# A change to a kernel

A Trainium2 kernel in raw Bass. Each change is traced through the code before it is run; then its result is given, and at the end why.

## The inputs

From the reference program:

~~~python
D_MODEL = 1024
BATCH = 1
SEQ = 512
DEPTH = 1
EPS = 1e-6
N_MOD = 6
CONV_WIDTH = D_MODEL
CONV_KERNEL = 31
MLSTM_HEADS = 4
MLSTM_HEAD_DIM = D_MODEL // MLSTM_HEADS
MLSTM_WIDTH = MLSTM_HEADS * MLSTM_HEAD_DIM
QK_CONV = 4
CHUNK = 64
D_FF = ((8 * D_MODEL + 3 * 256 - 1) // (3 * 256)) * 256
N_GLU = 2 * CONV_WIDTH
N_QK = 2 * MLSTM_WIDTH
N_V = MLSTM_WIDTH
N_O = MLSTM_WIDTH
N_IF = 2 * MLSTM_HEADS
N_MERGE = 2 * D_MODEL
N_IN = N_GLU + N_QK + N_V + N_O + N_IF + N_MERGE
IN_SPLITS = (N_GLU, N_GLU + N_QK, N_GLU + N_QK + N_V, N_GLU + N_QK + N_V + N_O,
             N_GLU + N_QK + N_V + N_O + N_IF)
F_BIAS_OFFSET = N_GLU + N_QK + N_V + N_O + MLSTM_HEADS
PLE_DIM = 256
D_MIX = D_MODEL
RET_HEADS = 4
RET_HEAD_DIM = 128
RET_WIDTH = RET_HEADS * RET_HEAD_DIM
RET_CHUNK = 128
MLA_HEADS = 8
MLA_NOPE_DIM = 64
MLA_ROPE_DIM = 32
MLA_QK_DIM = MLA_NOPE_DIM + MLA_ROPE_DIM
MLA_V_DIM = 64
MLA_WIDTH = MLA_HEADS * MLA_V_DIM
MLA_Q_LORA = 384
MLA_KV_LORA = 256
def setup_inputs(seed=0):
    out = dict(first_inputs(seed))
    for name, value in second_inputs(seed + 1).items():
        if name != "x":
            out[name + "_2"] = value
    return out
def setup_inputs(seed=0):
    import zlib
    import numpy as np
    out = dict(_drawn_inputs(seed))
    spreads = {}
    factors = {'conv_dw_b': 7.233,
     'conv_ln_b': 8.0,
     'b_conv_pw': 8.0,
     'qk_conv_b': 8.0,
     'mlstm_norm_g': 3.301,
     'mla_q_norm_2': 6.58,
     'mla_kv_norm_2': 4.16,
     'ple_norm_2': 3.585,
     'b_ple_gate_2': 8.0,
     'ret_gn_w_2': 8.0}
    for name, (base, spread) in spreads.items():
        noise = np.random.default_rng([zlib.crc32(name.encode()), seed]).standard_normal(out[name].shape)
        drawn = base * np.exp(spread * noise) if base else spread * noise
        out[name] = __import__('jax').numpy.asarray(drawn.astype(out[name].dtype))
    for name, factor in factors.items():
        out[name] = (out[name] * factor).astype(out[name].dtype)
    return out
~~~

## The kernel

This version passes the check below. Parts that the changes do not touch are left out, as marked.

~~~python
from contextlib import ExitStack
import numpy as np
import concourse.bass as bass
from concourse import mybir
ALU = mybir.AluOpType
ACT = mybir.ActivationFunctionType
AX = mybir.AxisListType
F32 = mybir.dt.float32
F32R = mybir.dt.float32r
I32 = mybir.dt.int32
D, S, T = 1024, 512, 4
NF = 2816
# ... lines 13 to 16 left out
NRAW, NSPL, NT = 4, 3, 6
# ... lines 18 to 29 left out
TWO_PI_2 = float(np.float32(int((2 * np.pi - TWO_PI_1) * 2 ** 21) / 2 ** 21))
TWO_PI_3 = float(np.float32(2 * np.pi - TWO_PI_1 - TWO_PI_2))
# ... lines 32 to 38 stand in the diff
class Ring:
    def __init__(self, first, n):
        self.free = [(first + i, ()) for i in range(n)]
    def take(self):
        return self.free.pop(0)
    def give(self, i, *labels):
        self.free.append((i, labels))
# ... lines 46 to 59 left out
    def at(self, *label):
        if not self.known:
            return None
        name, value = self.known[label]
        return self.sem(name), value
# ... lines 65 to 67 left out
    def wait_ge(self, *pairs):
        for pair in pairs:
            if pair is None:
                continue
            sem, value = pair
            if self.had.get(sem, 0) < value:
                self.had[sem] = value
                self.e.wait_ge(sem, value)
def plan():
    steps = []
    def add(name, *args):
        steps.append((name, args))
    main, misc, tmp = Ring(0, 4), Ring(4, 4), Ring(0, NT)
# ... lines 81 to 90 left out
    def fence(name):
        add("fence", name)
    units = []
    W = {"cut": 0, "used": 0, "finished": 0, "ahead": 4, "loaded": 0}
    lo_engine = ["dve"]
    def load():
# ... lines 97 to 103 stand in the diff
        was = lo_engine[0]
        lo_engine[0] = eng or was
        while W["cut"] < W["finished"] + W["ahead"] + more:
            split()
        lo_engine[0] = was
    def take(name, tile, first, size):
        units.append((name, tile, first, size))
        W["used"] += 1
        ready()
# ... lines 113 to 129 stand in the diff
            spare.pop(0)()
    def between():
        while later_ops and later_ops[0][0] <= tick[0]:
            later_ops.pop(0)[1]()
        tick[0] += 1
        step(rate[0])
# ... lines 136 to 142 left out
    def gemm(src, tile_no, kt, acts, evac):
        b, free = main.take()
        g = new_tile()
        k0 = 0
        while k0 < kt:
            kn = min(CHUNK, kt - k0)
            n = take(src, tile_no, k0 * 128, kn * 128)
            for ka in range(0, kn, 4):
                kb = min(ka + 4, kn)
                add("hl", b, acts, n, ka * 128, k0 + ka, k0 + kb, free)
                if ka == 0:
                    ready(more=1)
                if kb - ka == 4:
                    between()
            last = k0 + kn == kt
            add("lo", b, acts, n, 0, k0, k0 + kn, last, [("unit", n)] + [("tile", g)] * last)
            done()
            k0 += kn
            if k0 < kt:
                between()
        freed = evac(b, g)
        if freed is not None:
            main.give(b, *freed)
        between()
    def small(src, unit, count, kt, acts, evac):
# ... lines 168 to 183 left out
    def gemms(jobs, acts, together=2, hook=None, feed=None):
        group = []
        for src, tile_no, evac, then in jobs[:together]:
            b, free = main.take()
            group.append([b, free, take(src, tile_no, 0, 1024), new_tile(), evac, then])
        for k in range(9):
            if feed:
                feed(k)
            for b, free, n, g, _, _ in group:
                if k < 8:
                    add("hl", b, acts, n, k * 128, k, k + 1, free)
                if k:
                    add("lo", b, acts, n, (k - 1) * 128, k - 1, k, k == 8,
                        [("unit", n), ("tile", g)] if k == 8 else [])
                if k == 8:
                    done()
        if together == 2:
# ... lines 201 to 212 stand in the diff
                main.give(b, *freed)
            between()
            if then:
                then()
        for src, tile_no, evac, then in jobs[len(group):]:
            gemm(src, tile_no, 8, acts, evac)
            if then:
                then()
    def gemm_tok(src, block, kt, acts, evac):
        banks = [main.take() for _ in range(T)]
        g = new_tile()
        for k0 in range(0, kt, 2):
            n = take(src, block, k0 * 512, 1024)
            for k in range(2):
                last = k0 + k == kt - 1
# ... lines 228 to 237 left out
    class SumSq:
        def __init__(self, name):
            self.name, self.n, self.t = name, 0, None
            self.a, self.free = tmp.take()
            self.j = None
        def add(self, src, after, scale=None, eng="dve", last=False):
            if last:
                self.j, free = tmp.take()
                add("square", self.name, self.n, self.j, free, src, after, scale)
            elif self.n == 0:
                add("square", self.name, 0, self.a, self.free, src, after, scale)
                self.t = ("sq", self.name, 0)
            else:
                j, free = tmp.take()
                add("square", self.name, self.n, j, free, src, after, scale)
                add("sum", self.name, self.n, self.a, j, self.t, eng)
                self.t = ("ss", self.name, self.n)
                tmp.give(j, self.t)
            self.n += 1
            return ("sq", self.name, self.n - 1)
        def columns(self):
            b, bfree = misc.take()
            if self.name in BEFORE_LAST:
                add("columns_first", self.name, self.a, b, bfree, self.t)
                warm(*BEFORE_LAST[self.name])
                add("columns_last", self.name, self.j, b, ("sq", self.name, self.n - 1))
                tmp.give(self.j, ("cols", self.name))
            elif self.j is None:
                add("columns", self.name, self.a, b, bfree, self.t)
            else:
                add("columns_two", self.name, self.a, self.j, b, bfree, self.t, ("sq", self.name, self.n - 1))
                tmp.give(self.j, ("cols", self.name))
            tmp.give(self.a, ("cols", self.name))
            return b
# ... lines 272 to 275 left out
    def spread(name, src, after):
        b, bfree = misc.take()
        add("spread", name, src, b, bfree, after)
        return b
# ... lines 280 to 290 left out
    def rows_of(ss, width, between=(), behind=()):
# ... lines 292 to 301 left out
    def normed(name, n, b, after):
        js = [None] * n
        def first(i):
# ... lines 305 to 313 left out
    for _ in range(NRAW):
# ... lines 315 to 318 left out
    ss = SumSq("x0")
# ... lines 320 to 331 left out
    def mod_low(p):
        for z in range(2):
            add("normlo", "n1", 2 * p + z, low[p][z][0])
            tmp.give(low[p][z][0], ("hi", "n1", 2 * p + z), ("lo", "n1", 2 * p + z))
    split()
    split()
    mod_pair(0)
    mod_low(0)
# ... lines 340 to 345 stand in the diff
            if k < 4:
                mod_pair(k // 2 + 2)
# ... lines 348 to 353 left out
    def ada_more(count):
        for u in ada_left:
            nxt = u + 2 if u < 6 or 22 <= u < 30 else u + 6 if 8 <= u < 18 else None
            if nxt:
                add("ada_more", nxt)
        ada_left.clear()
        for _ in range(count):
            add("ada", ada_at[0])
            ada_left.append(ada_at[0])
            ada_at[0] += 1
    ada_at, ada_left = [0], []
    total = {}
    def conv_sum(i):
        if i == 1:
            total["j"], free = tmp.take()
            add("conv_sum", 1, total["j"], 0, 1, free)
            return
        add("conv_sum", i - 1, total["j"], None, i - 1, ())
        add("conv_sum", i, total["j"], None, i, ())
# ... lines 373 to 377 left out
        def evac(b, g):
            j, free = tmp.take()
            v, gv = pending["v"]
            add("glu", i, b, g, j, free)
            if i < 7:
                later_ops.append((tick[0] + 1, lambda: product(v, j)))
            else:
                product(v, j)
            tmp.give(j, ("conv_in", i))
            main.give(v, ("conv_in", i))
            return [("glu_gate", i)]
# ... lines 389 to 400 left out
    gemms([job for i in range(8) for job in glu(i)], "n1", 4, feed=mod_feed)
# ... lines 402 to 404 left out
    for blk in range(2):
        def evac(t, b, g):
            add("v", blk, t, b, g)
            return [("v", blk, t)]
        gemm_tok("w_v", blk, 8, "n1", evac)
    def gates(b, g):
        j, free = tmp.take()
        k, free2 = tmp.take()
        add("gates", b, g, j, free, k, free2)
        forget.extend((j, k))
# ... lines 415 to 420 stand in the diff
        yield
        add("log_forget", *forget)
        for j in forget:
            tmp.give(j, ("lf",))
        k1, free = tmp.take()
        fence("decay")
# ... lines 427 to 429 left out
            yield
        tmp.give(k1, ("decay", 3))
# ... lines 432 to 439 stand in the diff
    side.append(decays())
    fence("qk")
    xp_free = [[("zpad", 1)], [("zpad", 1)]]
    qk_used, held = [[], []], {"scored": 0}
    hm_ready = [False] * 8
    def qk_tile(h, z, i, toks, after):
        def evac(b, g):
            s = z % 2
            j, free = tmp.take()
            add("qk", h, z, i, s, b, g, j, free, xp_free[s])
            xp_free[s] = [("qk_conv", h, z, 3)]
            def silu():
                add("qk_silu", h, z, j, after)
                tmp.give(j, ("qk", h, z))
                toks.append(("qk", h, z))
            later_ops.append((tick[0] + 1, silu))
# ... lines 456 to 473 stand in the diff
            j, freej = tmp.take()
            add("score", h, k, s, b, free, j, freej, jm, jd, cb)
# ... lines 476 to 478 left out
                add("weigh", *weigh)
            weigh = (h, k, off, b, j)
# ... lines 481 to 487 stand in the diff
        held["scored"] = h + 1
        for t in range(T):
            b, free = misc.take()
# ... lines 491 to 514 stand in the diff
    def gate_mul(v, i):
        def evac(b, g):
            j, free = tmp.take()
            add("gate_mul", v, i, b, g, j, free)
# ... lines 519 to 540 stand in the diff
        add("ln_mean", b, free, i1, free1, total["j"])
        misc.give(b, ("ln_mean",))
        tmp.give(total["j"], ("ln_mm",))
        ss = SumSq("ln")
        add("ln_sub", 0, i1)
        for z in range(8):
# ... lines 547 to 572 stand in the diff
    for i in range(8):
        gemm("w_in", 40 + i, 8, "n1", gc_evac(i))
        ada_more(1)
    flush()
    fence("pw")
    def pw_evac(i):
# ... lines 579 to 590 stand in the diff
        def evac(b, g):
            add("out", i, b, g)
            ss.add(("XT", i), [("x", 1, i)], last=i == 7)
            return [("x", 1, i)]
        return evac
    gemms([("w_out", i, out_evac(i), lambda: ada_more(2 if ada_at[0] < 24 else 0)) for i in range(8)], "z", 0)
    gffn, gg = keepc(8), keepc(8)
    add("gains", gffn, gg)
    def ffn_up(which, acts, names, hook=None):
        jobs = []
        def part(i):
            pend = {}
            def keep(b, g):
                pend["j"], free = tmp.take()
                add("up_gate", which, i, b, g, pend["j"], free)
                return [("up_gate", which, i)]
            def evac(b, g):
                add("up", which, i, b, g, pend["j"])
                tmp.give(pend["j"], ("hi", f"m{which}", i), ("lo", f"m{which}", i))
                return [("up", which, i)]
# ... lines 611 to 616 stand in the diff
        gemms(jobs, acts, hook=hook)
    fence("f1")
    normed("n2", 8, rows_of(ss, D, (320,), (400, 400)), [("gffn",)])
    ffn_up(1, "n2", lambda i, z: ("w_up1", i + z * NFT))
    def rotary():
        j, free = tmp.take()
# ... lines 623 to 645 left out
        def evac(b, g):
            e = "pool" if i < 7 else "dve"
            add("down1", i, b, g, gg)
            ss1.add(("XT", i), [("x", 2, i)], eng=e)
            ss2.add(("XT", i), [("x", 2, i)], scale=("g_fin", i), eng=e)
            add("down1_lo", i, gg)
            return [("x", 2, i)]
        return evac
    side.append(rotary())
    rate[0] = 1
# ... lines 656 to 691 left out
        def evac(b, g):
            add("latent", name, i, b, g)
            ss.add((name, i), [("latent", name, i)], eng="pool")
            return [("latent", name, i)]
# ... lines 696 to 701 left out
        j, free = tmp.take()
# ... lines 703 to 707 left out
    def kr_evac(b, g):
        freed = rope_rows("kr", ("KR", 0), b, [("tile", g)])
# ... lines 710 to 713 left out
        def evac(b, g):
            j, free = tmp.take()
            k, free2 = tmp.take()
            add("rope_full", name, h, b, g, j, free, k, free2)
            tmp.give(j, (name, h))
            tmp.give(k, (name, h))
            return [("turned", name, h, 2)]
# ... lines 721 to 734 left out
    rate[0] = 0
# ... lines 736 to 756 left out
        b, free = misc.take()
# ... lines 758 to 763 left out
        b, free = misc.take()
# ... lines 765 to 789 left out
        b, free = main.take()
# ... lines 791 to 818 left out
    rate[0] = 1
# ... lines 820 to 825 left out
        def evac(b, g):
            j, free = tmp.take()
            b2, free2 = misc.take()
            add("rg", i, b, g, j, free, b2, free2)
            misc.give(b2, ("rg", i))
            tmp.give(j, ("rg", i))
            return [("rg_scaled", i)]
# ... lines 833 to 841 left out
        b, free = misc.take()
        add("mix_mla", i, b, free)
        misc.give(b, ("lo", "mix", 4 + i))
    rate[0] = 0
# ... lines 846 to 848 left out
        def evac(b, g):
            after = ss.add(("bank", b), [("tile", g)], eng="pool", last=i == 7)
            add("branch", name, i, b, after)
            return [("branch", name, i)]
        return evac
    def join_in_turn(name, b, then, later):
        def first(i):
# ... lines 856 to 859 left out
        for i in range(9):
            if i < 8:
                first(i)
            if i:
                later(i - 1)
            yield
        misc.give(b, ("join", name, 7))
# ... lines 867 to 877 stand in the diff
    for i in range(3):
        e_products[i]()
    r = root_of(ssm, D)
    for i in range(3, 5):
# ... lines 882 to 892 stand in the diff
        next(joined)
    add("warm", *late, (480, 480))
    misc.give(late[0])
    for _ in joined:
        pass
    add("e_spill")
# ... lines 899 to 913 stand in the diff
    for i in range(8):
        gemm("w_down", i, NFT, "m2", branch("FFO", i, ssf))
    fence("er")
# ... lines 917 to 923 stand in the diff
    def pg_evac(i):
        def evac(b, g):
            j, free = tmp.take()
            add("pg", i, b, g, j, free)
            tmp.give(j, ("x", 6, i))
            return [("pg_gate", i)]
# ... lines 930 to 933 left out
def program(nc, A, out, known):
    steps, units = plan()
    ctx = ExitStack()
    with ctx:
        G = Signals(lambda name: ctx.enter_context(nc.semaphore(name)), known)
        up, at = G.up, G.at
        def each(labels):
            return [at(*label) for label in labels]
# ... lines 942 to 944 left out
        P_ = [ctx.enter_context(nc.psum_tensor(f"bank{i}", [128, 512], F32)) for i in range(8)]
        o = 0
        XT = place("XT", o, [128, 8, S]); o += 16384
# ... lines 948 to 969 left out
        TMP = [place(f"tmp{i}", o + 2048 * i, [128, S]) for i in range(NT)]; o += 2048 * NT
        o += -(base + o) % 512
        B = o
# ... lines 973 to 975 left out
        CP = place("convin", B, [128, 8, 542])
# ... lines 977 to 1002 left out
        KR = place("kr", B + 59392, [128, S])
# ... lines 1004 to 1014 left out
        EE = place("ee", B + 16384, [128, 8, S])
# ... lines 1016 to 1057 left out
        def fenced(name, *engines):
            return [at("fence", name, e) for e in engines or ("PE", "ACT", "DVE", "POOL")]
        block = ctx.enter_context(nc.Block())
        newest = {}
        def follow(engine):
# ... lines 1063 to 1066 left out
            def fence(name):
                G.now["fence", name, engine] = newest[engine]
# ... lines 1069 to 1074 left out
        def _(e):
            w = Waited(e, G)
            def begin():
                for z in range(4):
                    q = slice(2 * z, 2 * z + 2)
                    e.dma_start(XT[:, q, :], A["xT"][:, q, :]).then_inc(
# ... lines 1081 to 1084 left out
                e.dma_start(C_[:], A["consts"]).then_inc(*up("d_consts", ("consts",), by=16))
            def load(n):
                name, tile, first, size = units[n]
                if n >= NRAW:
                    w.wait_ge(at("wh", n - NRAW), at("wl", n - NRAW))
                e.dma_start(raw(n), A[name][tile, :, first:first + size]).then_inc(
# ... lines 1091 to 1100 left out
            def ada_more(u):
                if u < 2:
                    w.wait_ge(*fenced("gc"))
                elif 8 <= u < 12:
                    w.wait_ge(*fenced("pw"))
                else:
                    w.wait_ge(at("ada", u - 6 if 8 <= u < 26 else u - 2))
                e.dma_start(MORE[more(u)][:], A["w_ada2"][u]).then_inc(*up(f"d_more{more(u)}", ("more", u), by=16))
# ... lines 1109 to 1141 left out
        def _(e):
            w = Waited(e, G)
            up, fence = follow("PE")
# ... lines 1145 to 1201 left out
            def spread(name, src, b, bfree, after):
                r = columns_of(src, T)
                w.wait_ge(*each(after), at("consts"), *each(bfree))
                for t in range(T):
                    m = e.matmul(P_[b][:, token(t)], r[:, t:t + 1].broadcast_to([128, 128]), IDENT, start=True, stop=True)
                m.then_inc(*up("s_rows", ("rows", name)))
# ... lines 1208 to 1215 left out
            def m_rows(h, b, free, j, freej, jd, freed):
# ... lines 1217 to 1284 left out
        def _(e):
            w = Waited(e, G)
            up, fence = follow("ACT")
            def split(n, eng):
# ... lines 1289 to 1337 left out
            def m_rows(h, b, free, j, freej, jd, freed):
                w.wait_ge(at("m_mm", h), *each(freej))
                e.activation(TMP[j][:], P_[b][:], ACT.Copy).then_inc(*up("s_weight", ("m_rows", h)))
            def score(h, k, s, b, free, j, freej, jm, jd, cb):
                w.wait_ge(at("dm", h), at("m_rows", h), at("cb"), *each(freej))
                for t in range(k, T):
                    n = sum(T - i for i in range(k)) + t - k
                    src = TMP[jd if t == k else jm][:, token(t)]
# ... lines 1346 to 1362 left out
            def gate_mul(v, i, b, g, j, free):
                w.wait_ge(at("tile", g), *each(free))
                bias = vec("b_mg", 8 + i) if v else vec("b_o", i)
                e.activation(TMP[j][:], P_[b][:], ACT.Sigmoid, bias=bias).then_inc(*up("s_gate", ("hm_gate", v, i)))
            def gc(i, b, g):
# ... lines 1368 to 1373 left out
            def ln_out(z, b):
# ... lines 1375 to 1377 left out
            def pw(i, b, g, j, free):
                w.wait_ge(at("merged_in", i), *fenced("pw"))
                e.activation(HH[:, i, :], TMP[j][:], ACT.Copy).then_inc(*up("s_cut_a", ("hi", "z", i)))
            def norm(name, i, j, free, b, after):
# ... lines 1382 to 1426 left out
            def k_copy(i, b, g):
                w.wait_ge(at("tile", g), *fenced("w2"))
# ... lines 1429 to 1453 left out
            def mix_ret():
                for h in range(4):
                    w.wait_ge(at("rg", h), *fenced("mix"))
                    e.activation(HH[:, h, :], RG[:, h, :], ACT.Copy).then_inc(*up("s_cut_a", ("hi", "mix", h)))
            def mix_mla(i, b, free):
                w.wait_ge(at("mo_tr", i))
                e.activation(HH[:, 4 + i, :], P_[b][:], ACT.Copy).then_inc(*up("s_cut_a", ("hi", "mix", 4 + i)))
# ... lines 1461 to 1464 left out
            def emb(i, b, g):
                w.wait_ge(at("tile", g), *fenced("wo"))
                e.activation(EE[:, i, :], P_[b][:], ACT.Copy).then_inc(*up("s_qkv", ("e", i)))
            def pf_hi(i):
                w.wait_ge(at("x", 4, i), *fenced("e"))
                e.activation(HH[:, i, :], XT[:, i, :], ACT.Copy, scale=vec("g_pf", i)).then_inc(
                    *up("s_cut_a", ("hi", "n4", i)))
            def x2_hi(i):
                w.wait_ge(at("x", 5, i))
                e.activation(HH[:, i, :], XT[:, i, :], ACT.Copy).then_inc(*up("s_cut_a", ("hi", "x2", i)))
# ... lines 1475 to 1486 left out
        def _(e):
            w = Waited(e, G)
            up, fence = follow("DVE")
            def split(n, eng):
# ... lines 1491 to 1494 left out
            def total(name, i, a, j, after, eng):
                if eng == "dve":
                    w.wait_ge(at("sq", name, i), at(*after))
                    e.tensor_tensor(TMP[a][:], TMP[a][:], TMP[j][:], ALU.add).then_inc(*up("s_sum", ("ss", name, i)))
            def rsqrt(name, src, v, q, r, n, scale, after):
                w.wait_ge(*each(after))
                e.tensor_scalar(sm(v, n), columns_of(src, n), scale, EPS, ALU.mult, ALU.add).then_inc(
                    *up("s_scale", ("rs1", name)))
                w.wait_ge(at("rs2", name))
                e.reciprocal(sm(r, n), sm(q, n)).then_inc(*up("s_scale", ("rs", name)))
# ... lines 1505 to 1524 left out
            def tap(i, j):
                src = CP[:, i, j:j + 512]
# ... lines 1527 to 1534 left out
            def conv_sum(i, j, first, z, free):
                a = TMP[j][:]
                w.wait_ge(at("tap", z, 30))
                if first is not None:
                    w.wait_ge(at("tap", 0, 30), *each(free))
                    ins = e.tensor_tensor(a, CO[:, 0, :], CO[:, 1, :], ALU.add)
                else:
                    w.wait_ge(at("conv_sum", z - 1))
                    ins = e.tensor_tensor(a, a, CO[:, z, :], ALU.add)
                ins.then_inc(*up("s_conv", ("conv_sum", z)))
            def v(blk, t, b, g):
                half = slice(blk * 512, (blk + 1) * 512)
                w.wait_ge(at("tile", g), at("vb"), *fenced("v"))
# ... lines 1548 to 1550 left out
            def log_forget(j, k):
                p = slice(32, 36)
                w.wait_ge(at("gate", 4), *fenced("v"))
                e.scalar_tensor_tensor(LF[:], TMP[j][p, :], 0.0, TMP[k][p, :], ALU.min, ALU.subtract).then_inc(
                    *up("s_decay", ("lf",)))
            def decay(t, k1, mus):
                q, last = token(t), slice((t + 1) * 128 - 1, (t + 1) * 128)
# ... lines 1558 to 1569 left out
                e.tensor_tensor(m1, MROW[:, last], BR[:, last], ALU.add).then_inc(*up("s_decay", ("decay", t)))
# ... lines 1571 to 1587 left out
            def qk(h, z, i, s, b, g, j, free, xp_free):
                for k in range(1, 4):
                    wt = V_[:, VEC["qk_w"] + 4 * i + k:VEC["qk_w"] + 4 * i + k + 1]
                    w.wait_ge(at("qk_conv", h, z, k - 1))
# ... lines 1592 to 1600 stand in the diff
                wide = (T - k) * 128
                w.wait_ge(at("sc_mm", h, k), at("exp", h, k))
# ... lines 1603 to 1619 left out
                e.tensor_tensor(sm(den, 4), sm(den, 4), gcol, ALU.max).then_inc(*up("s_head_d", ("h_den", h)))
# ... lines 1621 to 1623 left out
                e.tensor_tensor(sm(v2, 4), sm(r, 4), sm(r, 4), ALU.mult).then_inc(*up("s_head_d", ("h_r2", h)))
                w.wait_ge(at("h_r2", h))
                e.tensor_tensor(sm(ww, 4), sm(v2, 4), var, ALU.mult).then_inc(*up("s_head_d", ("hw", h)))
            def head_scale(h, cols, rr):
                st, ag, den, r, v2, ww, u = cols
                mean = sm(ag, 8).rearrange("p (t two) -> p t two", two=2)[:, :, 0]
                w.wait_ge(at("rs", ("head", h)))
                e.tensor_tensor(sm(u, 4), sm(r, 4), sm(rr, 4), ALU.mult).then_inc(*up("s_head_d", ("h_u", h)))
# ... lines 1632 to 1634 left out
            def gate_mul(v, i, b, g, j, free):
                w.wait_ge(at("hm_gate", v, i), at("hm", v, i))
                e.tensor_tensor(HM[:, i, :], HM[:, i, :], TMP[j][:], ALU.mult).then_inc(
                    *up("s_merge", ("hm", v + 1, i)))
# ... lines 1639 to 1641 left out
                    *up("s_norm", ("ln_sub", z)))
            def ln_out(z, b):
# ... lines 1644 to 1650 stand in the diff
                    *up("s_cut", ("lo", "a", z)))
            def pw(i, b, g, j, free):
                w.wait_ge(at("tile", g), at("gc", i), *each(free))
                e.scalar_tensor_tensor(TMP[j][:], P_[b][:], vec("b_pw", i), GC[:, i, :], ALU.add, ALU.mult).then_inc(
# ... lines 1655 to 1660 stand in the diff
            def out_(i, b, g):
                w.wait_ge(at("tile", g), at("x", 0, i), at("ada", 7))
                e.scalar_tensor_tensor(XT[:, i, :], P_[b][:], MOD[:, 16 + i:17 + i], XT[:, i, :], ALU.mult,
                                       ALU.add).then_inc(*up("s_x", ("x", 1, i)))
            def gains(gffn, gg):
# ... lines 1666 to 1670 left out
            def norm(name, i, j, free, b, after):
                if name == "n1":
                    x, col = XT[:, i, :], KEEP[:, GMIX + i:GMIX + i + 1]
                    w.wait_ge(at("rows", "x0"), at("x", 0, i), at("gmix", i // 2))
                elif name == "n2":
                    x, col = XT[:, i, :], KEEP[:, GFFN + i:GFFN + i + 1]
                    w.wait_ge(at("rows", "x1"), at("x", 1, i), *each(after))
                elif name == "cq":
                    x, col = CQ[:, i, :], vec("g_q", i)
                    w.wait_ge(at("rows", "cq"), at("latent", "CQ", i))
                else:
                    x, col = CKV[:, i, :], vec("g_kv", i)
                    w.wait_ge(at("rows", "ckv"), at("latent", "CKV", i))
# ... lines 1684 to 1686 left out
            def normlo(name, i, j):
# ... lines 1688 to 1691 left out
                if name in ("n1", "n2"):
                    shift = MOD[:, SHIFT[name] + i:SHIFT[name] + i + 1]
                    if name == "n2":
                        w.wait_ge(*fenced("f1"), at("ada", 15))
# ... lines 1696 to 1700 left out
            def up_gate(which, i, b, g, j, free):
                if which == 2:
                    w.wait_ge(at("tile", g), at("rrow", 2), *each(free))
                    e.tensor_tensor(TMP[j][:], P_[b][:], RROW[:], ALU.mult).then_inc(*up("s_ffn", ("up_gate", 2, i)))
            def up_(which, i, b, g, j):
                w.wait_ge(at("tile", g), at("up_gate", 1, i) if which == 1 else at("up_silu", i))
# ... lines 1707 to 1720 left out
            def rot_turns(z, m, j, k):
                ang, kk = TRIG[:, 2 * z, :], TMP[j][:]
                by = (2048.0, 1.0)[m]
                if m == 0:
                    w.wait_ge(at("rot_pos"), at("consts"), *fenced("rot"))
# ... lines 1726 to 1764 left out
            def down1_lo(i, gg):
                w.wait_ge(at("hi", "n3", i), *fenced("d1"))
                e.scalar_tensor_tensor(HL[:, i, :], XT[:, i, :], keep(gg + i, 1), HH[:, i, :].bitcast(F32), ALU.mult,
                                       ALU.subtract).then_inc(*up("s_cut", ("lo", "n3", i)))
            def fin_cols(r1, v, v2, b):
                w.wait_ge(at("rs", "x2"))
# ... lines 1771 to 1773 left out
            def fin_rcol(r1, r2, rcol):
                w.wait_ge(at("rs", "fin"))
                e.tensor_tensor(keep(rcol, 4), sm(r1, 4), sm(r2, 4), ALU.mult).then_inc(*up("s_scale", ("rcol",)))
            def fin_rows(b):
                w.wait_ge(at("rows", "fin"))
                e.tensor_copy(RROW[:], P_[b][:]).then_inc(*up("s_scale", ("rrow", 1)))
                w.wait_ge(at("rrow", 1), at("sin", 0), at("cos", 0))
                e.tensor_tensor(SINR, SINR, RROW[:], ALU.mult).then_inc(*up("s_scale", ("sin_r",)))
                e.tensor_tensor(COSR, COSR, RROW[:], ALU.mult).then_inc(*up("s_scale", ("trig_r",)))
            def fin_x(i, b):
                w.wait_ge(at("rows", "x2"), at("x", 2, i), at("lo", "n3", i), at("ss", "x2", 7), at("ss", "x2g", 7))
                e.scalar_tensor_tensor(XT[:, i, :], XT[:, i, :], vec("g_fin", i), P_[b][:], ALU.mult,
                                       ALU.mult).then_inc(*up("s_x", ("x", 3, i)))
            def latent(name, i, b, g):
                w.wait_ge(at("tile", g), at("rrow", 1), *fenced("w2"))
                e.tensor_tensor(TILES[name][:, i, :], P_[b][:], RROW[:], ALU.mult).then_inc(
                    *up("s_latent", ("latent", name, i)))
            def rope_rows(name, dst, b, after, j, free, k, free2):
                to = KR[64:96, :] if dst[0] == "KR" else QH[64:96, dst[1], :]
                w.wait_ge(*each(after), at("sin", 1), at("cos", 1), *each(free), *each(free2))
                w.wait_ge(*fenced("w2" if dst[0] == "KR" else "q"))
# ... lines 1795 to 1804 left out
            def rope_full(name, h, b, g, j, free, k, free2):
                w.wait_ge(at("tile", g), at("sin_r"), at("trig_r"), *each(free), *each(free2))
                e.tensor_tensor(TMP[j][:], P_[b][:], COSR, ALU.mult).then_inc(*up("s_rope", ("turned", name, h, 0)))
# ... lines 1808 to 1814 left out
            def k_rope():
                w.wait_ge(at("kr"), *fenced("w2"))
# ... lines 1817 to 1851 left out
            def ret_norm(h, b, aggs, r):
                w.wait_ge(at("rs", ("ret", h)))
# ... lines 1854 to 1858 left out
                e.tensor_tensor(TMP[j][:], P_[b][:], RROW[:], ALU.mult).then_inc(*up("s_head_d", ("rg_scaled", i)))
# ... lines 1860 to 1862 left out
            def mix_ret():
                for h in (0, 2):
                    w.wait_ge(at("hi", "mix", h))
                    e.tensor_tensor(HL[:, h, :], RG[:, h, :], HH[:, h, :].bitcast(F32), ALU.subtract).then_inc(
                        *up("s_cut", ("lo", "mix", h)))
            def mix_mla(i, b, free):
                w.wait_ge(at("hi", "mix", 4 + i))
# ... lines 1870 to 1876 left out
            def branch(name, i, b, after):
                w.wait_ge(at(*after), *fenced("wo" if name == "MIXO" else "d2"))
                e.tensor_scalar(TILES[name][:, i, :], P_[b][:], vec("g_post" if name == "MIXO" else "g_pof", i), None,
                                ALU.mult).then_inc(*up("s_branch", ("branch", name, i)))
            def join(name, i, b, j, free):
                ver = {"MIXO": 4, "FFO": 5}[name]
                w.wait_ge(at("rows", "mix" if name == "MIXO" else "ff"), at("branch", name, i), *each(free))
# ... lines 1884 to 1886 left out
                e.tensor_tensor(XT[:, i, :], XT[:, i, :], TMP[j][:], ALU.add).then_inc(*up("s_x", ("x", ver, i)))
# ... lines 1888 to 1891 left out
            def rrow2(b):
                w.wait_ge(at("rows", "x4"))
                e.tensor_copy(RROW[:], P_[b][:]).then_inc(*up("s_scale", ("rrow", 2)))
            def ecol(a, r):
                w.wait_ge(at("rs", "e"))
                e.tensor_copy(keep(a, 4), sm(r, 4)).then_inc(*up("s_scale", ("ecol",)))
            def x2_lo(i):
                if i % 3 == 0:
                    w.wait_ge(at("hi", "x2", i))
                    e.tensor_tensor(HL[:, i, :], XT[:, i, :], HH[:, i, :].bitcast(F32), ALU.subtract).then_inc(
                        *up("s_cut", ("lo", "x2", i)))
            def e_scale(b):
                w.wait_ge(at("rows", "e"), at("e_back"))
# ... lines 1905 to 1907 left out
            def pg(i, b, g, j, free):
                w.wait_ge(at("pg_gate", i), at("es", i))
                e.tensor_tensor(TMP[j][:], TMP[j][:], EE[:, i, :], ALU.mult).then_inc(*up("s_x", ("pg_mul", i)))
                w.wait_ge(at("pg_mul", i), at("x", 5, i), at("lo", "x2", i))
                e.tensor_tensor(XT[:, i, :], XT[:, i, :], TMP[j][:], ALU.add).then_inc(*up("s_x", ("x", 6, i)))
            run({"split": split, "sum": total, "rsqrt": rsqrt,
# ... lines 1914 to 1920 stand in the diff
                 "fin_x": fin_x, "latent": latent, "rope_rows": rope_rows, "kr_scale": kr_scale,
                 "rope_full": rope_full, "k_copy": k_copy, "k_rope": k_rope, "mla_score": mla_score,
                 "mla_out": mla_out, "ret_score": ret_score, "ret_stats": ret_stats, "ret_norm": ret_norm, "rg": rg,
                 "mix_ret": mix_ret, "mix_mla": mix_mla, "p_cut": p_cut, "branch": branch, "join": join,
                 "pf_lo": pf_lo, "rrow2": rrow2, "ecol": ecol, "x2_lo": x2_lo, "e_scale": e_scale, "pg": pg,
                 "fence": fence})
        @block.gpsimd
        def _(e):
            w = Waited(e, G)
            up, fence = follow("POOL")
# ... lines 1931 to 1936 left out
            def split(n, eng):
# ... lines 1938 to 1944 left out
            def total(name, i, a, j, after, eng):
                if eng == "pool":
                    w.wait_ge(at("sq", name, i), at(*after))
                    e.tensor_tensor(TMP[a][:], TMP[a][:], TMP[j][:], ALU.add).then_inc(*up("s_sum_p", ("ss", name, i)))
            def v_begin():
                w.wait_ge(*fenced("v"))
                e.memset(XP[:, :, 0:3], 0.0).then_inc(*up("s_set", ("zpad", 1)))
                e.memset(VT[:, :, :, 256:257], 1.0).then_inc(*up("s_set", ("v_ones",)))
            def decay_begin(k1, free, mus):
                w.wait_ge(*each(free))
                e.memset(TMP[k1][0:4, 0:128], 1.0).then_inc(*up("s_set", ("one_row",)))
                w.wait_ge(*fenced("decay"))
                e.memset(KEEP[0:4, mus:mus + 1], 0.0).then_inc(*up("s_set", ("mu0",)))
            def normlo(name, i, j):
# ... lines 1959 to 1969 left out
            def rope_full(name, h, b, g, j, free, k, free2):
                to = (RQ if name == "rq" else RK)[:, h % 2, :]
                w.wait_ge(at("turned", name, h, 2), *fenced("w2"))
# ... lines 1973 to 1975 left out
            def mix_ret():
                for h in (1, 3):
                    w.wait_ge(at("hi", "mix", h))
                    e.tensor_tensor(HL[:, h, :], RG[:, h, :], HH[:, h, :].bitcast(F32), ALU.subtract).then_inc(
                        *up("s_cut_p", ("lo", "mix", h)))
            def x2_lo(i):
                if i % 3:
                    w.wait_ge(at("hi", "x2", i))
                    e.tensor_tensor(HL[:, i, :], XT[:, i, :], HH[:, i, :].bitcast(F32), ALU.subtract).then_inc(
# ... lines 1985 to 1993 left out
def _several(w, c):
    t = _tiles(w)
    n, _, k = t.shape
# ... lines 1997 to 2003 left out
def layout(x):
# ... lines 2005 to 2015 left out
    o["w_in"] = _tiles(np.concatenate([win[:, 0:4096], win[:, 5120:6144], win[:, 6152:8200]], axis=1))
# ... lines 2017 to 2021 left out
    o["w_pw"] = _tiles(x["w_conv_pw"][0])
# ... lines 2023 to 2042 left out
    parts = {
# ... lines 2044 to 2094 left out
~~~

## The check

Each version is built for the chip and then run in the instruction-level simulator with its race detector on. The run must end, and the outputs must be finite and agree with the reference within bounds. A version can fail by a data race, a semaphore race, a deadlock, NaN or inf, wrong values, a read of memory that it has not written, or a refusal by the build. The simulator fills memory that was never written with NaN and refuses most reads of bytes that still belong to an earlier tile.

## Change 1, to the kernel above

~~~diff
--- before.py
+++ after.py
@@ -32,7 +32,13 @@
 MAGIC = 12582912.0
 PI_IN = 3.14159250259
 GMIX, GFFN = 0, 72
-BY_DMA = (5, 25)
+BY_DMA = (*range(6, 25),)
+ATTEND = (3, 2, 0, 7)
+ORDER = [(0, 0), (0, 1), (0, 2), (1, 0), (0, 3), (1, 1), (1, 2), (1, 3)]
+TAPS = [[0, 0, 0, 1], [1, 1, 1, 1], [1, 1, 1, 1], [1, 1, 1, 1], [1.6, 1.6, 1.6, 1.6], [1.6, 1.6, 1.6, 1.6],
+        [1.6, 1.6, 1.6, 1.6], [1.6, 1.6, 1.6, 1.6]]
+LENT = 2
+LNORM = (4, 1, 3, 4, 1, 2)
 BEFORE_LAST = {"x1": (384,)}
 SHIFT = {"n1": 0, "n2": 24}
 SCALE = 1.0 / float(np.sqrt(96.0))
@@ -97,7 +103,7 @@
         add("load", W["loaded"])
         W["loaded"] += 1
     def split():
-        add("split", W["cut"], "dma" if BY_DMA[0] <= W["cut"] < BY_DMA[1] else lo_engine[0])
+        add("split", W["cut"], "dma" if W["cut"] in BY_DMA else lo_engine[0])
         W["cut"] += 1
         load()
     def ready(eng=None, more=0):
@@ -113,17 +119,18 @@
         return W["used"] - 1
     def done():
         W["finished"] += 1
-    side, spare, later_ops = [], [], []
+    side, tail, spare, later_ops = [], [], [], []
     rate, due, tick = [0, 0], [0.0], [0]
     def step(n=1):
         for _ in range(n):
-            while side:
-                if next(side[0], True):
-                    side.pop(0)
-                    continue
-                break
+            for line in (tail, side):
+                while line:
+                    if next(line[0], True):
+                        line.pop(0)
+                        continue
+                    break
     def flush():
-        while side:
+        while side or tail:
             step()
     def background(n):
         for _ in range(min(n, len(spare))):
@@ -201,12 +208,13 @@
             ready("dve")
         if hook:
             parts = hook()
-            next(parts)
-            src, tile_no, evac, then = jobs[together]
             held = []
-            gemm(src, tile_no, 8, acts, lambda b, g: held.append((b, g)))
-            next(parts, None)
-            group.append([held[0][0], (), None, held[0][1], evac, then])
+            for k in range(next(parts)):
+                src, tile_no, evac, then = jobs[together + k]
+                gemm(src, tile_no, 8, acts, lambda b, g: held.append((b, g)))
+                group.append([held[k][0], (), None, held[k][1], evac, then])
+                next(parts, None)
+            side.clear()
         for b, _, _, g, evac, then in group:
             freed = evac(b, g)
             if freed is not None:
@@ -340,6 +348,7 @@
     split()
     split()
     mod_pair(1)
+    main.free += [misc.take() for _ in range(LENT)]
     def mod_feed(k):
         if k % 2 == 0 and k < 6:
             mod_low(k // 2 + 1)
@@ -415,6 +424,7 @@
         return [("gate", 0), ("gate", 1)]
     forget = []
     gemm("w_if", 0, 8, "n1", gates)
+    misc.free += [main.take() for _ in range(LENT)]
     cb, gd, mus = keepc(40), keepc(16), keepc(8)
     def decays():
         yield
@@ -432,8 +442,8 @@
         for k in range(T):
             add("decay_rows", k)
             yield
-        yield
-        yield
+        for _ in range(5):
+            yield
         b, free = misc.take()
         add("decay_cols", b, free, cb, gd)
         misc.give(b, ("cb",), ("gd",))
@@ -456,18 +466,16 @@
             return [("xp", h, z)]
         return evac
     def attend(h, toks):
-        while len(toks) < 4:
-            yield
-        yield
-        yield
-        yield
         s = (h + 1) % 2
         mb, free = misc.take()
         jm, freem = tmp.take()
         jd, freed = tmp.take()
         add("m_rows", h, mb, free, jm, freem, jd, freed)
-        misc.give(mb, ("m_rows", h))
-        yield
+        misc.give(mb, ("m_rows", h), ("dm", h))
+        while len(toks) < 4:
+            yield
+        for _ in range(ATTEND[0]):
+            yield
         off, weigh = 0, None
         for k in range(T):
             b, free = misc.take()
@@ -481,7 +489,8 @@
             off += (T - k) * 128
             yield
         add("weigh", *weigh)
-        yield
+        for _ in range(ATTEND[1]):
+            yield
         tmp.give(jm, ("exp", h, 3))
         tmp.give(jd, ("exp", h, 3))
         qk_used[s] = [("sc_mm", h, 3)]
@@ -491,24 +500,28 @@
             add("vals", h, t, b, free)
             misc.give(b, ("ht", h, t))
             yield
+        tail.append(turned(h))
+    def turned(h):
+        for _ in range(ATTEND[2]):
+            yield
         cols = [scratch(24), scratch(8)] + [scratch(4) for _ in range(5)]
         add("head_norm", h, cols, gd)
         r = rsqrt(("head", h), ("small", cols[5]), 4, 1.0, [("hw", h)])
         add("head_scale", h, cols, r)
-        for _ in range(5):
+        for _ in range(ATTEND[3]):
             yield
         for d in range(2):
-            b, free = misc.take()
+            b, free = main.take()
             add("turn", h, d, b, free)
-            misc.give(b, ("hm", 0, 2 * h + d))
+            main.give(b, ("hm", 0, 2 * h + d))
             hm_ready[2 * h + d] = True
-    rate[:] = [1, 0.6]
-    for h in range(4):
+    def heads(h):
         toks = []
         while h >= 2 and held["scored"] < h - 1:
             step()
         for z in range(4):
             i = 2 * h + z % 2 + (8 if z >= 2 else 0)
+            rate[:] = [1, TAPS[h][z]]
             used = qk_used[(h + 1) % 2] + ([("decay_tr",)] if h == 1 else [])
             gemm("w_in", 16 + i, 8, "n1", qk_tile(h, z, i, toks, used))
         side.append(attend(h, toks))
@@ -519,22 +532,11 @@
             tmp.give(j, ("hm", v + 1, i))
             return [("hm_gate", v, i)]
         return evac
-    rate[:] = [1, 1.65]
-    for n, (first, i) in enumerate([(32, i) for i in range(6)] + [(48, i) for i in range(6)] +
-                                   [(32, 6), (32, 7), (48, 6), (48, 7)]):
-        while not hm_ready[i]:
-            step()
-        gemm("w_in", first + i, 8, "n1", gate_mul(0 if first == 32 else 1, i))
-    background(1000)
-    fence("gc")
-    conv_sum(7)
-    def gc_evac(i):
-        def evac(b, g):
-            add("gc", i, b, g)
-            return [("gc", i)]
-        return evac
     def layer_norm():
-        for _ in range(3):
+        while spare:
+            yield
+        conv_sum(7)
+        for _ in range(LNORM[5]):
             yield
         b, free = misc.take()
         i1, free1 = tmp.take()
@@ -547,26 +549,45 @@
             if z < 7:
                 add("ln_sub", z + 1, i1)
             ss.add(("CO", z), [("ln_sub", z)], last=z == 7)
-            if z % 2:
+            if z % LNORM[1] == LNORM[1] - 1:
                 yield
         tmp.give(i1, ("ln_sub", 7))
-        for _ in range(5):
+        for _ in range(LNORM[2]):
             yield
         r = root_of(ss, D)
-        for _ in range(3):
+        for _ in range(LNORM[3]):
             yield
         b = spread("ln", ("small", r), [("rs", "ln")])
         yield
-        for z in range(10):
+        fence("ln")
+        for z in range(9):
             if z < 8:
                 add("ln_out", z, b)
-            if z > 1:
-                add("ln_cut", z - 2)
-            if z == 4:
+            if z:
+                add("ln_cut", z - 1)
+            yield
+            if z % LNORM[4] == LNORM[4] - 1:
                 yield
         misc.give(b, ("ln_mul", 7))
+    def gates_on(h):
+        for z in range(4):
+            rate[:] = [1, TAPS[4 + h][z]]
+            i = 2 * h + z % 2
+            while not hm_ready[i]:
+                step()
+            gemm("w_in", (32, 48)[z // 2] + i, 8, "n1", gate_mul(z // 2, i))
+    for work, h in ORDER:
+        (heads, gates_on)[work](h)
+        if (work, h) == ORDER[LNORM[0]]:
+            side.append(layer_norm())
+    background(1000)
+    fence("gc")
+    def gc_evac(i):
+        def evac(b, g):
+            add("gc", i, b, g)
+            return [("gc", i)]
+        return evac
     rate[:] = [1, 0]
-    side.append(layer_norm())
     add("csil", 1)
     add("ada_more", 0)
     add("ada_more", 1)
@@ -579,12 +600,15 @@
         def evac(b, g):
             j, free = tmp.take()
             add("pw", i, b, g, j, free)
+            if i < 6:
+                ada_more(1)
+            add("pw_lo", i, j)
             tmp.give(j, ("hi", "z", i), ("lo", "z", i))
             return [("pw", i)]
         return evac
     for u in range(8, 14):
         add("ada_more", u)
-    gemms([("w_pw", i, pw_evac(i), lambda: ada_more(1)) for i in range(8)], "a")
+    gemms([("w_pw", i, pw_evac(i), None) for i in range(8)], "a")
     rate[:] = [0, 0]
     ss = SumSq("x1")
     def out_evac(i):
@@ -611,6 +635,8 @@
             return [(*names(i, 0), keep, None), (*names(i, 1), evac, None)]
         for i in range(NFT):
             jobs += part(i)
+        if which == 2:
+            jobs = [(*job[:3], e_squares) if 4 <= n < 13 else job for n, job in enumerate(jobs)]
         if which == 1:
             jobs = [(*job[:3], lambda: ada_more(1 if ada_at[0] < 32 else 0)) if n % 2 else job
                     for n, job in enumerate(jobs)]
@@ -867,11 +893,10 @@
     def join(*args):
         for _ in join_in_turn(*args):
             pass
-    ssm, sse = SumSq("mix"), SumSq("e")
+    ssm = SumSq("mix")
     gemms([("w_o", i, branch("MIXO", i, ssm), (lambda: add("p_cut")) if i == 3 else None) for i in range(8)], "mix")
     def e_evac(i, b, g):
         add("e", i, b, g)
-        sse.add(("EE", i), [("e", i)], eng="pool")
         return [("e", i)]
     e_products = [product for u in range(2) for product in small("w_pp", u, 4, 2, "p", e_evac)]
     fence("e")
@@ -882,11 +907,9 @@
         e_products[i]()
     ready(more=1)
     b = spread("mix", ("small", r), [("rs", "mix")])
-    ss = SumSq("x4")
     late = misc.take()
     def pf_later(i):
         add("pf_lo", i)
-        ss.add(("XT", i), [("x", 4, i)], eng="pool")
     joined = join_in_turn("MIXO", b, lambda i: add("pf_hi", i), pf_later)
     for i in range(5, 8):
         e_products[i]()
@@ -899,15 +922,33 @@
     fence("f2")
     ecol = keepc(4)
     def ffn_rows():
+        ss = SumSq("x4")
+        for i in range(8):
+            ss.add(("XT", i), [("x", 4, i)], last=i == 7)
+        yield 2
         r = root_of(ss, D)
+        def rows():
+            yield
+            b = spread("x4", ("small", r), [("rs", "x4")])
+            add("rrow2", b)
+            misc.give(b, ("rrow", 2))
+            yield
+        side.append(rows())
+        rate[0] = 1
         yield
-        b = spread("x4", ("small", r), [("rs", "x4")])
-        add("rrow2", b)
-        misc.give(b, ("rrow", 2))
+        rate[0] = 0
+    def e_sum():
+        sse = SumSq("e")
+        for i in range(8):
+            sse.add(("EE", i), [("e", i)], last=i == 7)
+            yield
         b = sse.columns()
         r = rsqrt("e", ("bank", b), T, 1.0 / D, [("cols", "e")])
         add("ecol", ecol, r)
         misc.give(b, ("rs", "e"))
+    e_sums = e_sum()
+    def e_squares():
+        next(e_sums, None)
     ffn_up(2, "n4", lambda i, z: (("w_gate", "w_up")[z], i), ffn_rows)
     fence("d2")
     ssf = SumSq("ff")
@@ -917,7 +958,7 @@
     add("e_reload")
     join("FFO", rows_of(ssf, D, (320,), (512, 512)), lambda i: add("x2_hi", i), lambda i: add("x2_lo", i))
     def e_rows():
-        yield
+        yield 1
         b = spread("e", ("keep", ecol), [("ecol",)])
         add("e_scale", b)
         misc.give(b, ("es", 7))
@@ -1592,9 +1633,9 @@
                     e.scalar_tensor_tensor(TMP[j][:], XP[:, s, k:k + 512], wt, TMP[j][:], ALU.mult, ALU.add).then_inc(
                         *up("s_qk_conv", ("qk_conv", h, z, k)))
             def m_rows(h, b, free, j, freej, jd, freed):
-                w.wait_ge(at("m_rows", h), at("consts"), *each(freed))
+                w.wait_ge(at("m_mm", h), at("consts"), *each(freed))
                 e.tensor_tensor(TMP[jd][:].rearrange("p (t q) -> p t q", t=T),
-                                TMP[j][:].rearrange("p (t q) -> p t q", t=T),
+                                P_[b][:].rearrange("p (t q) -> p t q", t=T),
                                 MBIG.unsqueeze(1).broadcast_to([128, T, 128]), ALU.add).then_inc(
                     *up("s_head_d", ("dm", h)))
             def weigh(h, k, off, b, j):
@@ -1644,7 +1685,7 @@
                 w.wait_ge(at("rows", "ln"), at("ln_sub", z))
                 e.tensor_tensor(CO[:, z, :], CO[:, z, :], P_[b][:], ALU.mult).then_inc(*up("s_norm", ("ln_mul", z)))
             def ln_cut(z):
-                w.wait_ge(at("ln_act", z), *fenced("gc"))
+                w.wait_ge(at("ln_act", z), *fenced("ln"))
                 e.tensor_copy(AH[:, z, :], CO[:, z, :]).then_inc(*up("s_cut", ("hi", "a", z)))
                 w.wait_ge(at("hi", "a", z))
                 e.tensor_tensor(AL[:, z, :], CO[:, z, :], AH[:, z, :].bitcast(F32), ALU.subtract).then_inc(
@@ -1655,6 +1696,7 @@
                     *up("s_merge", ("pw", i)))
                 w.wait_ge(at("pw", i), at("hm", 2, i))
                 e.tensor_tensor(TMP[j][:], TMP[j][:], HM[:, i, :], ALU.add).then_inc(*up("s_merge", ("merged_in", i)))
+            def pw_lo(i, j):
                 w.wait_ge(at("hi", "z", i), *fenced("pw"))
                 e.tensor_tensor(HL[:, i, :], TMP[j][:], HH[:, i, :].bitcast(F32), ALU.subtract).then_inc(
                     *up("s_cut", ("lo", "z", i)))
@@ -1914,7 +1956,7 @@
                  "mod_dots": mod_dots, "ada": ada, "glu_mul": glu_mul, "tap": tap, "conv_sum": conv_sum, "v": v, "log_forget": log_forget, "decay": decay,
                  "decay_rows": decay_rows, "decay_cols": decay_cols, "qk": qk, "m_rows": m_rows, "weigh": weigh,
                  "head_norm": head_norm, "head_scale": head_scale, "gate_mul": gate_mul, "ln_sub": ln_sub,
-                 "ln_cut": ln_cut, "ln_out": ln_out, "pw": pw, "out": out_, "gains": gains, "norm": norm, "normlo": normlo,
+                 "ln_cut": ln_cut, "ln_out": ln_out, "pw": pw, "pw_lo": pw_lo, "out": out_, "gains": gains, "norm": norm, "normlo": normlo,
                  "up_gate": up_gate, "up": up_, "rot_pos": rot_pos, "rot_turns": rot_turns, "rot_less": rot_less,
                  "rot_sin": rot_sin, "rot_cos": rot_cos, "rot_cos2": rot_cos2, "down1": down1,
                  "down1_lo": down1_lo, "fin_cols": fin_cols, "fin_rcol": fin_rcol, "fin_rows": fin_rows,
~~~

### Trace

1. The diff, hunk by hunk.
- Constants: `BY_DMA` becomes the tuple 6..24; new `ATTEND`, `ORDER`, `TAPS`, `LENT`, `LNORM`.
- `split`: membership test; unit 5 leaves the "dma" path.
- `step`/`flush`: a second generator queue, `tail`.
- `gemms` hook: the first yield gives a count of held gemms; `side.clear()`.
- `LENT`: two PSUM banks move from `misc` to `main`, two move back after `w_if`.
- `decays`: five yields instead of two.
- `attend`: `m_rows` is planned before the wait on `toks`; bank `mb` is freed by `("m_rows", h)` and `("dm", h)`.
- `turned`: head norm moves to `tail`; `turn` takes `main` banks.
- `heads`, `gates_on`, `ORDER`: gate gemms interleave with heads; `layer_norm` starts after `ORDER[4]`; new fence "ln".
- `pw_evac`: `pw_lo` split off; `ada_more(1)` only for `i < 6`.
- `ffn_up(2)`, `ffn_rows`, `e_sum`: sums "x4" and "e" move later; `e_rows` yields 1.
- DVE `m_rows`: waits on `("m_mm", h)`, reads `P_[b]` instead of `TMP[j]`.
- DVE `ln_cut`: fence "ln". `pw_lo` is registered.

2. `m_rows` for one head. The plan issues one step, `add("m_rows", h, mb, free, jm, freem, jd, freed)`, and three engines have a handler of that name. The PE body is left out; both readers wait on its label `("m_mm", h)`.
- ACT, unchanged: `w.wait_ge(at("m_mm", h), *each(freej))`, then `e.activation(TMP[j][:], P_[b][:], ACT.Copy)`, which raises `("m_rows", h)`.
- DVE before: `w.wait_ge(at("m_rows", h), ...)`, reading the SBUF copy `TMP[j]`.
- DVE after: `w.wait_ge(at("m_mm", h), at("consts"), *each(freed))`, reading `P_[b][:]` viewed as [128, 4, 128].

The operand is legal: `P_[b]` is the PSUM input, `MBIG` is the input already in use, and the output `TMP[jd]` is in SBUF. The matmul writes the bank before both reads. `P_[b]` is [128, 512] fp32, 2 KiB per partition, one whole bank, and both engines read all of it on all four quadrants.

3. Does any wait place the ACT copy and the DVE add one after the other?
- The removed wait `("m_rows", h)` was the edge from ACT's copy to DVE.
- `("consts",)` is the early constant load.
- `freed` comes from `tmp.take()` before the `add`, so it names earlier steps that released slot `jd`. The same holds for `freej` on ACT.
- `("dm", h)` is awaited by ACT in `score`, which follows the copy in ACT's stream, so it orders only later work.
- `misc.give(mb, ("m_rows", h), ("dm", h))` makes the next writer of the bank wait for both readers. It closes the write-after-read and leaves the two readers unrelated.
- Earlier waits of either engine name only steps planned before `m_rows`, so no chain passes through the other engine's read.

For h = 0: `attend(0)` is appended after the four gemms of `heads(0)`; its first `next` takes `mb` and plans `m_rows`. PE raises `("m_mm", 0)` and both engines are released by that one increment. Heads 1, 2 and 3 repeat the pattern. The Trainium skill, "PSUM — Partial Sum Buffer", states that any two engines on one bank and quadrant at once collide, a ScalarE read against a VectorE read included, that the hardware does not arbitrate, and that colliding readers mostly get wrong data. The two reads are unordered on every schedule: a PSUM bank conflict.

4. The lent banks. `misc` starts as banks 4..7; the takes before the loan are partly left out. `main` grows to six entries with their free labels, and `gemms(..., "n1", 4, ...)` holds four at once. After `w_if` two entries return with their labels, so `misc` has four again, possibly under other bank numbers. Each label travels with its bank, which keeps the reuse waits intact.

5. `turn` on `main`. It runs from `step()`, either inside a gemm that holds one bank or in the `hm_ready` loop. It takes a bank and returns it at once with `("hm", 0, 2 * h + d)`. The label names the reader as before. The gate gemm waits in the plan on `hm_ready[i]`, and DVE `gate_mul` waits on `("hm", v, i)`.

6. Do the plan loops end? `ORDER` runs heads 0, 1, 2, gates 0, head 3, gates 1, 2, 3. `step` advances `tail` and `side` once each, so `turned(h)` progresses and sets `hm_ready`. `layer_norm` is appended after `(0, 3)`, behind `attend(3)`, so its `while spare: yield` cannot block an attend. `spare` is drained by lines left out and by `background(1000)`. TMP use: `total["j"]`, `jm`, `jd`, a score slot and a qk slot make five of six; `k1` is released inside `decays`, ahead of `attend(0)`. An empty ring would show at build time, and the deciding ticks are left out.

7. `ln_cut` under fence "ln". It writes `AH` and `AL` after the newest label of each engine at the fence. The gc gemms can still be running at that point. The placement of `AH` and `AL` is left out, so this stays open.

8. The `ada` count. Before: eight calls in the gc loop and eight in pw give 16; `out` adds 2 while below 24, so four tiles reach 24. After: 8 + 6 = 14; `out` runs 16, 18, 20, 22, 24 over five tiles. The total is the same. `out_` needs `("ada", 7)`, reached in the gc loop. `normlo` "n2" needs `("ada", 15)`, planned in the first `out` job, before "f1". The loads 8..13 precede the calls for 8..13, and `ada_more(0)` still drains `ada_left`.

9. `pw_lo` keeps `("hi", "z", i)` and fence "pw". ACT raises that label after `("merged_in", i)`, so the read of `TMP[j]` follows DVE's own write, and the slot is freed by both labels.

10. The hook. `ffn_rows` yields 2: banks held are two plus two, all four of `main`. No `turn` runs here. After held gemm 0, `root_of` is planned and `rows()` queued at rate 1. Held gemm 1 with kt = 8 calls `between()` several times; the first yields, the second plans `spread` and `rrow2`, before any `up_gate` waits on `("rrow", 2)`. `e_rows` yields 1, the old behaviour.

11. `e_squares` is attached to jobs 4..12: nine calls, eight squares and one final call for `columns`, `rsqrt` and `ecol`. Jobs 4 onward run through the tail loop, which calls `then`. These reads of `EE` now come after `e_spill` and fence "f2". What overwrites `B + 16384` and when is left out; tile 7 is read after job 11. This is a possible second fault, far later in the program.

12. Weighing. Step 3 is certain from printed lines and is met at head 0, ahead of the open points in steps 7 and 11. A ring exhaustion at build time (step 6) would come earlier but is not shown by any count. The forecast is a data race: the unordered ACT and DVE reads of bank `mb`.

Verdict before the run: it fails with a data race (chance of passing: 14 in 100).

### Result

The version failed with a data race.

~~~text
PsumBankConflict: PSUM bank conflict (core 0): Activation READ(bank5) and the earlier DVE READ(bank5) both use PSUM bank 5, partitions 0-31, and nothing orders them: the earlier instruction is DVE instruction #290 and engine Activation is only synchronized with DVE instructions through #289.
Prior Instruction I-11252 : DVE TensorTensor wait:S[d_consts]>=16 out=[dt.float32@tmp1_81_set:[[512, 128], [1, 512]]] in=[dt.float32@bank5_set:[[512, 128], [1, 512]], dt.float32@consts_64_set+128:[[388, 128], [0, 4], [1, 128]]] op=AluOpType.add  update:S[s_head_d]++1
Current Instruction I-8970 : ACT Activation wait:S[s_qk]>=2 out=[dt.float32@tmp2_82_set:[[512, 128], [1, 512]]] in=[dt.float32@bank5_set:[[512, 128], [1, 512]], 0, 1, 0] func=ActivationFunctionType.Copy  update:S[s_weight]++1
~~~

## Trying a fix

Step 3 found this fault: ACT's Copy (I-8970) and DVE's add (I-11252, instruction #290) both read bank 5, and Activation is synchronized with DVE only through #289. ACT must wait for `("dm", h)`; this leaves DVE's direct read of the bank intact.

~~~diff
--- before.py
+++ after.py
@@ -1378,5 +1378,5 @@
                 e.activation(QK[:, (h + 1) % 2, z, :], TMP[j][:], ACT.Silu).then_inc(*up("s_qk", ("qk", h, z)))
             def m_rows(h, b, free, j, freej, jd, freed):
-                w.wait_ge(at("m_mm", h), *each(freej))
+                w.wait_ge(at("m_mm", h), at("dm", h), *each(freej))
                 e.activation(TMP[j][:], P_[b][:], ACT.Copy).then_inc(*up("s_weight", ("m_rows", h)))
             def score(h, k, s, b, free, j, freej, jm, jd, cb):
~~~

The ACT copy now starts only after the DVE add has completed, for all four heads. The new edge closes no cycle: DVE's `m_rows` waits on the matmul, the constants and earlier releases, never on this copy. ACT already waited for `("dm", h)` in `score`, so the semaphore use is not new. The remaining risk is a hidden second fault, at fence "ln" or in the later reads of `EE`, which left-out placements decide. Chance of passing: 66 in 100.

The patched version passed the check.

The run confirms that the wait on `("dm", h)` orders the ACT copy after the DVE add, with no deadlock; the patched version was not run on a chip. This cures the fault with one edge, and DVE still reads the bank directly. It gives up the overlap of the two reads. The alternative place is DVE's `m_rows`, which could wait on `("m_rows", h)` and still read the bank; that version was not run.

## Why change 1 failed

The deciding rule is in the Trainium skill, "PSUM — Partial Sum Buffer": two engines on one bank and quadrant at once collide, read against read included. Before the change ACT alone read the bank in `m_rows`, and DVE read the SBUF copy `TMP[j][:]` after ACT signalled it. A chip would be harmed whenever the two reads overlap in time: that page reports status 1004 and mostly wrong data for colliding readers.

The trace in hindsight. Step 3 decided it, and it holds. The PE body behind `("m_mm", h)` was left out, and the message does not print which head failed. Steps 4, 6, 7 and 11 rested on left-out lines. The build succeeded, so no ring ran empty (step 6). The patched version differs only in one wait of ACT's `m_rows`, so it keeps fence "ln" (step 7) and the late reads of `EE` (step 11, the possible second fault); neither failed the check there, and no run on a chip was made.

To carry over. When a change redirects a VectorE or ScalarE read from an SBUF copy to the PSUM bank itself, list every other engine that reads or writes the same quadrants of that bank, and find the wait that orders each such access against the new read. A shared wait on the producing matmul and a release label for each reader do not order them.
